# A change to a kernel

A Trainium2 kernel in Tile. Each change is traced through the code before it is run; then its result is given, and at the end why.

## The inputs

From the reference program:

~~~python
D_MODEL = 1024
BATCH = 1
SEQ = 2048
DEPTH = 2
N_EVEN = (DEPTH + 1) // 2
N_ODD = DEPTH // 2
DN_ALPHA = (2.0 * DEPTH) ** 0.25
DN_BETA = (8.0 * DEPTH) ** -0.25
RNN_WIDTH = D_MODEL // 2
RNN_HEADS = 8
RNN_HEAD_DIM = RNN_WIDTH // RNN_HEADS
CONV_WIDTH = 4
RG_C = 8.0
MLA_HEADS = 8
MLA_NOPE = 64
MLA_ROPE = 32
MLA_V = 64
MLA_Q_RANK = D_MODEL // 4
MLA_KV_RANK = D_MODEL // 8
MLA_WIDTH = MLA_HEADS * MLA_V
ROPE_THETA = 10000.0
Q_BLOCK = 128
AB_WIDTH = RNN_WIDTH + MLA_WIDTH
AB_IN = RNN_WIDTH + AB_WIDTH + MLA_Q_RANK + MLA_KV_RANK + MLA_ROPE
SSD_INNER = 2 * D_MODEL
SSD_HEAD_DIM = 64
SSD_HEADS = SSD_INNER // SSD_HEAD_DIM
SSD_GROUPS = 4
SSD_STATE = 128
SSD_CHUNK = 128
SSD_CONV_DIM = SSD_INNER + 2 * SSD_GROUPS * SSD_STATE
SSD_IN = SSD_INNER + SSD_CONV_DIM + SSD_HEADS
kernel_name = "hybrid_rglru_mla_ssd_deepnorm"
~~~

The reference program's inputs, by name, type and shape:

~~~text
x: float32 [1, 2048, 1024]
positions: int32 [1, 2048]
ab_w_in: float32 [1, 1024, 1952]
ab_conv_w: float32 [1, 4, 512]
ab_conv_b: float32 [1, 512]
ab_gate_a_w: float32 [1, 8, 64, 64]
ab_gate_a_b: float32 [1, 512]
ab_gate_x_w: float32 [1, 8, 64, 64]
ab_gate_x_b: float32 [1, 512]
ab_lambda: float32 [1, 512]
mla_q_norm: float32 [1, 256]
mla_kv_norm: float32 [1, 128]
mla_w_uq: float32 [1, 256, 768]
mla_w_ukv: float32 [1, 128, 1024]
ab_w_out: float32 [1, 1024, 1024]
ab_ln_g: float32 [1, 1024]
ab_ln_b: float32 [1, 1024]
ssd_w_in: float32 [1, 1024, 5152]
ssd_conv_w: float32 [1, 4, 3072]
ssd_conv_b: float32 [1, 3072]
ssd_dt_bias: float32 [1, 32]
ssd_a_log: float32 [1, 32]
ssd_d: float32 [1, 32]
ssd_norm: float32 [1, 2048]
ssd_w_out: float32 [1, 2048, 1024]
ssd_ln_g: float32 [1, 1024]
ssd_ln_b: float32 [1, 1024]
~~~

## The kernel

This version passes the check below. Parts that the changes do not touch are left out, as marked.

~~~python
import math
from contextlib import ExitStack
import concourse.bass as bass
import concourse.tile as tile
from concourse import mybir
F32 = mybir.dt.float32
F32R = mybir.dt.float32r
I32 = mybir.dt.int32
AF = mybir.ActivationFunctionType
ALU = mybir.AluOpType
AX = mybir.AxisListType
P = 128
SEQ = 2048
DM = 1024
CH = 512
NCH = SEQ // CH
KB = DM // P
NT = SEQ // P
ALPHA = (2.0 * 2) ** 0.25
NEG = -2.0 ** 100
SCALE = 96 ** -0.5
C_ID, C_TRI, C_ONE = 0, 128, 256
C_FREQ, C_PH, C_TURN = 384, 416, 448
# ... lines 24 to 30 stand in the diff
VB = 2
SP, F1, F2 = 4, 6, 3
VISITS = ([(t, (0,)) for t in range(F1 + F2)] + [(t, (1,)) for t in range(F1 + F2)]
          + [(t, (0, 1)) for t in range(F1 + F2, NT)])
XS = (2, 3, 6, 7, 8, 9, 4, 5, 0, 1)
class K:
    def __init__(self, tc, A, out, dbg=None):
        self.tc, self.nc, self.A, self.out, self.dbg = tc, tc.nc, A, out, dbg or {}
        self.defer = []
        self.unit = 0
    def later(self, lag, fn):
        self.defer.append((self.unit + lag, fn))
    def tick(self):
        self.unit += 1
        while True:
            due = [d for d in self.defer if d[0] <= self.unit]
            if not due:
                return
            d = due[0]
            self.defer.remove(d)
            d[1]()
    def flush(self):
        while self.defer:
            self.tick()
    def flush_of(self, *names):
        while True:
# ... lines 57 to 61 left out
    def load_at(self, at, slot, src, lag=3, eng=None, rows=None):
        nc, box = self.nc, []
        eng = eng or (nc.vector, nc.gpsimd)
        def read():
            st = self.stp.tile([P, 1024], F32, tag="st", name="st")
            nc.sync.dma_start(out=st, in_=src)
            box.append(st)
        def split():
            dst = self.W[:, slot] if isinstance(slot, int) else slot
            hi, lo = dst[:, 0:1024], dst[:, 1024:2048]
            if rows is not None:
                for k in range(2):
                    h, w = slice(512 * k, 512 * k + 512), rows[:, k:k + 1]
                    nc.scalar.activation(out=hi[:, h], in_=box[0][:, h], func=AF.Copy, scale=w)
                    nc.vector.scalar_tensor_tensor(out=lo[:, h], in0=box[0][:, h], scalar=w, in1=hi[:, h].bitcast(F32),
                                                   op0=ALU.mult, op1=ALU.subtract)
                return
            if eng[0] is nc.vector:
                nc.scalar.copy(hi, box[0])
            else:
                nc.gpsimd.tensor_scalar(out=hi, in0=box[0], scalar1=1.0, scalar2=0.0, op0=ALU.mult, op1=ALU.add)
            for k in range(2):
                h = slice(512 * k, 512 * k + 512)
                self.lo(eng[k], lo[:, h], box[0][:, h], hi[:, h])
        self.later(at + lag, split)
        if at:
            self.later(at, read)
# ... lines 89 to 91 left out
        return self.pp.tile([P, 512], F32, tag="ps", name="ps")
    def lo(self, eng, out, src, hi):
        eng.tensor_tensor(out=out, in0=src, in1=hi.bitcast(F32), op=ALU.subtract)
    def mm3(self, ps, terms):
        n = len(terms)
        for i, ((ah, al), (bh, bl)) in enumerate(terms):
            if i and i % 4 == 0:
                self.tick()
            self.nc.tensor.matmul(ps, ah, bh, start=(i == 0), stop=False)
            self.nc.tensor.matmul(ps, ah, bl, start=False, stop=False)
            self.nc.tensor.matmul(ps, al, bh, start=False, stop=(i == n - 1))
    def load_w(self, slot, src):
        nc = self.nc
        st = self.stp.tile([P, 1024], F32, tag="st", name="st")
        nc.sync.dma_start(out=st, in_=src)
        hi, lo = self.W[:, slot, 0:1024], self.W[:, slot, 1024:2048]
        nc.scalar.copy(hi, st)
        self.lo(nc.gpsimd, lo, st, hi)
    def ktile(self, idx):
        i = idx % self.nring
        t = self.ring[:, i, :] if i < 10 else self.W[:, (i - 10) // 2, (i % 2) * 1024:(i % 2) * 1024 + 1024]
        return t[:, 0:512], t[:, 512:1024]
    def run(self):
        nc, tc, A = self.nc, self.tc, self.A
        with ExitStack() as ctx:
            dp = ctx.enter_context(tc.tile_pool(name="dram", bufs=1, space=bass.MemoryType.DRAM))
            core = ctx.enter_context(tc.tile_pool(name="core", bufs=1))
            ctx.enter_context(tc.manual_schedule())
            self.W = core.tile([P, 10, 2048], F32R, name="W")
            self.core = core
            self.stp = ctx.enter_context(tc.tile_pool(name="stp", bufs=2))
# ... lines 123 to 129 left out
            D = self.D = {}
            D["y0"] = dp.tile([NT, P, KB, P], F32, name="d_y0")
            D["sg"] = dp.tile([4, P, SEQ], F32, name="d_sg")
            D["kr"] = dp.tile([NCH, P, 2, 512], F32R, name="d_kr")
            D["q"] = dp.tile([8, NCH, P, 512], F32, name="d_q")
            D["k"] = dp.tile([4, NCH, P, 2, 512], F32R, name="d_k")
            D["x1"] = dp.tile([SEQ, DM], F32, name="d_x1")
            D["x1T"] = dp.tile([NCH, P, KB, 2, 512], F32R, name="d_x1T")
            D["li"] = dp.tile([len(GROUPS), 512], F32, name="d_li")
            D["cs"] = dp.tile([NT, 32, P], F32, name="d_cs")
            D["tab"] = dp.tile([NCH, 4, P, 4, 5, 8], F32, name="d_tab")
            D["y1"] = dp.tile([NT, P, 16, P], F32, name="d_y1")
            self.pp = ctx.enter_context(tc.tile_pool(name="ps", bufs=8, space=bass.MemoryType.PSUM))
# ... lines 143 to 163 left out
    def xdma(self, c, kp):
        if kp in (0, 2) or self.xall:
            st = self.xsp.tile([P, 2, 512], F32, tag="xs", name="xs", bufs=1 + self.xall)
        else:
            st = self.stp.tile([P, 2, 512], F32, tag="st", name="st")
        self.nc.sync.dma_start(out=st, in_=self.A["xT"][c % NCH, :, 2 * kp:2 * kp + 2, :])
        return st
    def xsplit(self, c, kp, st):
        nc = self.nc
        for j in range(2):
            hi, lo = self.xk(c, 2 * kp + j)
            (nc.vector.tensor_copy if j and kp == 3 else nc.scalar.copy)(hi, st[:, j])
            self.lo(nc.vector if j else nc.gpsimd, lo, st[:, j], hi)
    def xk(self, c, kb):
        return self.ktile(self.xbase + c * KB + kb)
    def wblk(self, slot, kb):
        w = self.W[:, slot, :]
        return w[:, kb * 128:kb * 128 + 128], w[:, 1024 + kb * 128:1024 + kb * 128 + 128]
    def layer0(self):
        nc, tc, A = self.nc, self.tc, self.A
# ... lines 184 to 205 left out
        with ExitStack() as c2:
            self.at = c2.enter_context(tc.tile_pool(name="at", bufs=1))
            self.prp = lambda: c2.enter_context(tc.tile_pool(name="pr", bufs=2))
            self.phase_attn()
            self.flush()
    def chunk_units(self, c, units, more, done=0):
        nxt = {}
        for u, fn in enumerate(units):
# ... lines 214 to 219 left out
            fn()
# ... lines 221 to 223 left out
    def phase_a1(self):
        nc, A, p, v = self.nc, self.A, self.a1, self.nc.vector
        wab = p.tile([P, 4, 2, 2, 128], F32R, name="wab")
        gst = [p.tile([P, 2, 512], F32, tag="aa", name="aa", bufs=2)[:, 0] for _ in range(2)]
        for st in gst:
            nc.gpsimd.memset(st, 0.0)
        ws = self.stp.tile([P, 1024], F32, tag="st", name="st")
        xs = [p.tile([P, 2, 512], F32, tag=k, name=k, bufs=2) for k in ("xc", "r", "ig", "hh")]
        for kp in range(4):
            if kp < 2:
                nc.sync.dma_start(out=ws[:, 512 * kp:512 * kp + 512], in_=A["wA"][0][:, 512 * kp:512 * kp + 512])
            nc.sync.dma_start(out=xs[kp], in_=A["xT"][0, :, 2 * kp:2 * kp + 2, :])
        for kp in range(4):
            if kp < 2:
                hi, lo = (self.W[:, 2, 1024 * i + 512 * kp:1024 * i + 512 * kp + 512] for i in range(2))
                nc.scalar.copy(hi, ws[:, 512 * kp:512 * kp + 512])
                self.lo(v, lo, ws[:, 512 * kp:512 * kp + 512], hi)
            self.xsplit(0, kp, xs[kp])
        self.load_w(3, A["wA"][1])
# ... lines 243 to 264 left out
        def load_gates():
            for n, nm in enumerate(("rga", "rgx")):
                st = gst[n].rearrange("p (k n) -> p k n", k=4)
                nc.scalar.copy(wab[:, :, n, 0, :], st)
                self.lo(v, wab[:, :, n, 1, :], st, wab[:, :, n, 0, :])
        self.later(GT, load_gates)
        def mask():
            nc.scalar.copy(self.im[:, 0], self.ident)
            nc.scalar.copy(self.im[:, 1], ns)
# ... lines 274 to 278 left out
        def pair(c, q):
# ... lines 280 to 283 left out
            def conv(j, ps):
# ... lines 285 to 289 left out
                nc.scalar.activation(out=o, in_=ps, func=AF.Identity, scale=w(3), bias=v0[:, V_CB + b:V_CB + b + 1])
                for k in range(3):
                    d = 3 - k
                    for dst, src in ((o[:, d:], ps[:, :512 - d]), (o[:, :d], halo[:, b, k:])):
                        v.scalar_tensor_tensor(out=dst, in0=src, scalar=w(k), in1=dst, op0=ALU.mult, op1=ALU.add)
                v.tensor_copy(halo[:, b], ps[:, 509:512])
                def split():
                    hl = p.tile([P, 2, 512], F32R, tag="hl", name="hl", bufs=2)
                    nc.scalar.copy(hl[:, 0], o)
                    self.lo(v, hl[:, 1], o, hl[:, 0])
                    self.later(GL, lambda: gates(j, hl))
                self.later(2, split)
            def gates(j, hl):
                b = 2 * q + j
                for n, (k, vb) in enumerate((("r", V_BA), ("ig", V_BX))):
                    ps = self.psum()
                    self.mm3(ps, [((wab[:, b, n, 0], wab[:, b, n, 1]), (hl[:, 0], hl[:, 1]))])
# ... lines 307 to 312 left out
            def tail1():
                a, r, ig, xc = (T[k] for k in ("aa", "r", "ig", "xc"))
                for j in range(2):
                    b = 2 * q + j
                    nc.scalar.activation(out=a[:, j], in_=r[:, j], func=AF.Exp, scale=ca[:, b:b + 1])
                for j in range(2):
                    b = 2 * q + j
                    nc.scalar.activation(out=r[:, j], in_=r[:, j], func=AF.Tanh, scale=nca[:, b:b + 1])
                for j in range(2):
                    nc.gpsimd.tensor_tensor(out=ig[:, j], in0=ig[:, j], in1=xc[:, j], op=ALU.mult)
            def tail2():
# ... lines 324 to 326 left out
                for j in range(2):
                    v.scalar_tensor_tensor(out=r[:, j], in0=a[:, j], scalar=1.0, in1=r[:, j],
                                           op0=ALU.add, op1=ALU.mult)
                    nc.gpsimd.tensor_tensor(out=ig[:, j], in0=ig[:, j], in1=r[:, j], op=ALU.mult)
            def tail3():
                a, h, ig, sg = (T[k] for k in ("aa", "hh", "ig", "sg"))
                for j in range(2):
                    b = 2 * q + j
                    v.tensor_tensor_scan(out=h[:, j], data0=a[:, j], data1=ig[:, j],
                                         initial=carry[:, b:b + 1], op0=ALU.mult, op1=ALU.add)
# ... lines 337 to 343 left out
            def unit(j, gate):
                u = q * 4 + gate * 2 + j
                if c == 0 and u < 6:
                    nw = (0, 1, 4, 5, 2, 3, 6, 7)[u + 2]
                    self.load_at(0, 2 + nw, A["wA"][nw], 2)
                if c == NCH - 1 and u >= 4:
# ... lines 350 to 360 left out
        for c in range(NCH):
            self.chunk_units(c, pair(c, 0) + pair(c, 1), True)
    def load_wc(self, s, at=1):
        nc = self.nc
        box = []
        def read():
            st = self.stp.tile([P, 2, 416], F32, tag="st", name="st")
            nc.sync.dma_start(out=st, in_=self.A["wC"][:, 2 * s:2 * s + 2, :])
            box.append(st)
        def split():
            w = self.W[:, (4, 5, 8, 9)[s], 0:1664].rearrange("p (h k n) -> p h k n", h=2, k=2)
            nc.scalar.copy(w[:, 0], box[0])
            for k, eng in enumerate((nc.vector, nc.gpsimd)):
                self.lo(eng, w[:, 1, k], box[0][:, k], w[:, 0, k])
        self.later(at + 2, split)
        self.later(at, read)
    def wc(self, kb):
        w = self.W[:, (4, 5, 8, 9)[kb // 2], 0:1664].rearrange("p (h k n) -> p h k n", h=2, k=2)
        return w[:, 0, kb % 2], w[:, 1, kb % 2]
    def a2_gate(self, b, c):
        ps = self.psum()
        self.mm3(ps, [(self.wblk((2, 3, 6, 7)[b], kb), self.xk(c, kb)) for kb in range(KB)])
# ... lines 383 to 387 left out
    def a2_begin(self):
        self.xbase = NCH * KB
# ... lines 390 to 397 left out
        for b in range(4):
            self.a2_first.append(self.a2_gate(b, 0))
            self.tick()
    def phase_a2(self):
        nc, A, p, v0, v = self.nc, self.A, self.a2, self.v0, self.nc.vector
        for b in range(4):
            self.a2_gate_post(b, 0, self.a2_first[b])
        self.cT = [self.ctp.tile([P, 2, 3, 512], F32R, name=f"cT{c}") for c in range(NCH)]
        self.wkv = self.ctp.tile([P, 2, 1024], F32R, name="wkv")
        self.rope = self.ctp.tile([P, NT, 64], F32, name="rope")
        def table():
# ... lines 409 to 415 left out
            v.tensor_tensor(out=k, in0=k, in1=row(C_TURN), op=ALU.add)
            v.tensor_scalar(out=k, in0=k, scalar1=12582912.0, scalar2=None, op0=ALU.add)
            v.tensor_scalar(out=k, in0=k, scalar1=-12582912.0, scalar2=None, op0=ALU.add)
            for cw in (6.28125, 0.0019340515136718750, 1.2556659e-06):
                v.scalar_tensor_tensor(out=ang, in0=k, scalar=-cw, in1=ang, op0=ALU.mult, op1=ALU.add)
            v.tensor_tensor(out=ang, in0=ang, in1=row(C_PH), op=ALU.add)
            v.tensor_scalar(out=ang, in0=ang, scalar1=-3.1415925, scalar2=3.1415925, op0=ALU.max, op1=ALU.min)
            self.later(3, lambda: sines(ang))
        def sines(ang):
# ... lines 425 to 427 left out
            nc.gpsimd.tensor_scalar(out=rope[:, :, 16:32], in0=rope[:, :, 0:16], scalar1=1.0, scalar2=0.0, op0=ALU.mult, op1=ALU.add)
            nc.gpsimd.tensor_scalar(out=rope[:, :, 32:48], in0=rope[:, :, 48:64], scalar1=-1.0, scalar2=0.0, op0=ALU.mult, op1=ALU.add)
# ... lines 430 to 432 left out
        def ctile(c, t):
            ps = self.psum()
            terms = []
            for kb in range(KB):
                hi, lo = self.xk(c, kb)
                terms.append(((hi[:, t * 128:t * 128 + 128], lo[:, t * 128:t * 128 + 128]), self.wc(kb)))
            self.mm3(ps[:, 0:416], terms)
            def post():
# ... lines 441 to 444 left out
                nc.gpsimd.tensor_scalar(out=s[:, 2:3], in0=s[:, 0:1], scalar1=1.0 / 256, scalar2=1e-6, op0=ALU.mult, op1=ALU.add)
                nc.gpsimd.tensor_scalar(out=s[:, 3:4], in0=s[:, 1:2], scalar1=1.0 / 128, scalar2=1e-6, op0=ALU.mult, op1=ALU.add)
                nc.gpsimd.tensor_tensor(out=s[:, 0:2], in0=s[:, 2:4], in1=self.half[:, 0:1].to_broadcast([P, 2]), op=ALU.pow)
                def norm():
                    nc.scalar.activation(out=cn[:, 0:256], in_=ps[:, 0:256], func=AF.Copy, scale=s[:, 0:1])
                    nc.scalar.activation(out=cn[:, 256:384], in_=ps[:, 256:384], func=AF.Copy, scale=s[:, 1:2])
                    nc.scalar.copy(cn[:, 384:416], ps[:, 384:416])
                def turn():
# ... lines 453 to 457 left out
                    v.tensor_tensor(out=cn[:, 384:512].rearrange("p (a b) -> p a b", a=4),
                                    in0=kk[:, 0:1].to_broadcast([P, 4, 32]), in1=kk[:, 1:2].to_broadcast([P, 4, 32]), op=ALU.add)
                self.later(1, norm)
                self.later(3 if c else 5, turn)
                self.later(5 if c else 8, lambda: post2(cn))
            def post2(cn):
# ... lines 464 to 468 left out
                lo = self.cT[c][:, 1, :, t * 128:t * 128 + 128]
                nc.scalar.copy(hi, p3[:, 0:3])
                self.lo(v, lo, p3[:, 0:3], hi)
                kr = self.W[:, 4 + t % 2, 1664:1920].rearrange("p (s n) -> p s n", s=2)
                nc.scalar.copy(kr[:, 0], p3[:, 3])
                self.lo(v, kr[:, 1], p3[:, 3], kr[:, 0])
# ... lines 475 to 477 left out
        for c in range(NCH):
            gs = [lambda b=b: gate(b, c) for b in range(4)] if c else []
            cs = [lambda t=t: ctile(c, t) for t in range(4)]
            self.chunk_units(c, gs + cs if c else [lambda: None] + cs, c + 1 < NCH, 0 if c else DONE)
            if c == 1:
                self.load_scaled(self.wkv[:, 0], self.wkv[:, 1], A["wkv"], v0[:, V_KN:V_KN + 1], 4)
    def load_scaled(self, dst_hi, dst_lo, src, g, lag):
        nc = self.nc
        st = self.stp.tile([P, 1024], F32, tag="st", name="st")
        nc.sync.dma_start(out=st, in_=src)
        def split():
            nc.gpsimd.tensor_scalar(out=st, in0=st, scalar1=g, scalar2=0.0, op0=ALU.mult, op1=ALU.add)
            nc.scalar.copy(dst_hi, st)
            self.lo(nc.gpsimd, dst_lo, st, dst_hi)
        self.later(lag, split)
# ... lines 493 to 495 left out
    def qkv_begin(self):
        nc, A, v = self.nc, self.A, self.nc.vector
        vv = self.W[:, 0:8, :].rearrange("p (a b) (k n) -> p a b k n", b=2, n=128)
        cT = self.cT
        self.cnt = 0
        def vunit(tt):
# ... lines 502 to 506 left out
            def post():
                for b in range(2):
                    hi = vv[:, :, b, tt, 64 * b:64 * b + 64]
                    lo = vv[:, :, b, tt, 64 - 64 * b:128 - 64 * b]
                    nc.scalar.copy(hi, p4[:, :, b])
                    self.lo(v, lo, p4[:, :, b], hi)
            self.later(1, post)
        def kunit(pr, c):
            ps = self.psum()
            self.mm3(ps, [((self.wkv[:, 0, pr * 128:pr * 128 + 128], self.wkv[:, 1, pr * 128:pr * 128 + 128]),
                           (cT[c][:, 0, 2], cT[c][:, 1, 2]))])
            def post():
                hl = self.stage()
                nc.scalar.copy(hl[:, 0], ps)
                self.lo(v, hl[:, 1], ps, hl[:, 0])
                nc.sync.dma_start(out=self.D["k"][pr, c].bitcast(F32), in_=hl.bitcast(F32))
            self.later(1, post)
        for kb in range(2):
            self.load_scaled(self.W[:, 8 + kb, 0:1024], self.W[:, 8 + kb, 1024:2048], A["wq"][:, kb, :],
                             self.v0[:, V_QN + kb:V_QN + kb + 1], 12 + 4 * kb)
        for c in range(NCH):
# ... lines 528 to 534 left out
    def phase_qkv(self):
        nc, p = self.nc, self.a3
        cT, D = self.cT, self.D
        T = {}
        def factors(c):
# ... lines 540 to 543 left out
            for e in range(2):
                nc.scalar.activation(out=t[64 * e:64 * e + 64], in_=pt[0:64], func=AF.Copy, scale=SCALE)
        def qunit(h, c):
            ps = self.psum()
            w = lambda s, kb: self.W[:, 8 + kb, s * 1024 + h * 128:s * 1024 + h * 128 + 128]
            self.mm3(ps, [((w(0, kb), w(1, kb)), (cT[c][:, 0, kb], cT[c][:, 1, kb])) for kb in range(2)])
            def post():
# ... lines 551 to 553 left out
                nc.scalar.activation(out=qf[o], in_=ps[o], func=AF.Copy, scale=SCALE)
# ... lines 555 to 559 left out
        for n, (pr, c, e) in enumerate(GROUPS):
            if n < 8:
                self.attn_kv(n)
            qunit(2 * pr + e, c)
# ... lines 564 to 571 left out
    def load_k(self, pr, kc, e):
        r = slice(64 * e, 64 * e + 64)
        self.nc.sync.dma_start(out=self.ring[r, 4 * e + kc, :].bitcast(F32),
                               in_=self.D["k"][pr, kc, r].bitcast(F32).rearrange("p s n -> p (s n)"))
    def attn_kv(self, i):
        kc, e = divmod(i, 2)
        r = slice(64 - 64 * e, 128 - 64 * e)
        self.nc.sync.dma_start(out=self.ring[r, 4 * e + kc, :].bitcast(F32),
                               in_=self.D["kr"][kc, r].bitcast(F32).rearrange("p s n -> p (s n)"))
        self.load_k(0, kc, e)
    def load_q(self, n):
        pr, c, e = GROUPS[n]
        self.qst[n] = self.stp.tile([P, 512], F32, tag="st", name="st")
        self.nc.sync.dma_start(out=self.qst[n], in_=self.D["q"][2 * pr + e, c])
    def split_q(self, n):
        nc, st, t = self.nc, self.qst.pop(n), self.ring[:, 8 + n % 2, :]
        nc.gpsimd.tensor_scalar(out=t[:, 0:512], in0=st, scalar1=1.0, scalar2=0.0, op0=ALU.mult, op1=ALU.add)
        self.lo(nc.gpsimd, t[:, 512:1024], st, t[:, 0:512])
    def phase_attn(self):
        nc, A, p, v = self.nc, self.A, self.at, self.nc.vector
        vv = self.W[:, 0:8, :].rearrange("p h (k n) -> p h k n", n=128)
        ring, D = self.ring, self.D
        N = len(GROUPS)
        im = self.im
        ptx = p.tile([P, 2, 1024], F32R, name="ptx")
        g, li, y = (p.tile([P, 512], F32, name=k) for k in ("g", "li", "y"))
        half = lambda e: slice(64 * e, 64 * e + 64)
        mx = [p.tile([P, 12], F32, name=f"mx{i}") for i in range(6)]
        sms = [p.tile([P, 8], F32, name=f"ls{i}") for i in range(4)]
        prp = self.prp()
        prob, sums, accs = {}, {}, {}
        ready, flow = [], []
        def scores(n, i):
# ... lines 605 to 611 stand in the diff
            ls = sums[n]
            def bank(kc):
                nw = 512 if kc < c else 128 * (i + 1)
                ps = self.psum()
                k = ring[:, 4 * e + kc, :]
                nc.tensor.matmul(ps[:, 0:nw], qh, k[:, 0:nw], start=True, stop=False)
                nc.tensor.matmul(ps[:, 0:nw], qh, k[:, 512:512 + nw], start=False, stop=False)
                nc.tensor.matmul(ps[:, 0:nw], ql, k[:, 0:nw], start=False, stop=kc < c)
# ... lines 620 to 631 stand in the diff
                        trans()
                    prob[n] = prp.tile([P, 7424], F32, tag="pr", name="pr")
                ps, nw = banks[b]
# ... lines 635 to 641 stand in the diff
            def total():
                if c:
# ... lines 644 to 652 stand in the diff
            i0 = max(0, kb - 4 * c)
            ps = self.psum()
            for i in range(i0, 4):
                o = 512 * c * i + 64 * i * (i + 1) + kb * 128
                nc.tensor.transpose(ps[:, i * 128:i * 128 + 128], prob[n][:, o:o + 128], self.ident)
            self.cnt += 1
            k = self.cnt % 6
            hl = self.W[:, 8 + k // 2, k % 2 * 1024:k % 2 * 1024 + 1024] if k < 4 else ptx[:, k - 4]
            hl = hl.rearrange("p (s n) -> p s n", s=2)
            w = slice(128 * i0, 512)
            self.later(TL, lambda: nc.scalar.copy(hl[:, 0, w], ps[:, w]))
            self.later(TL + 1, lambda: self.lo(v, hl[:, 1, w], ps[:, w], hl[:, 0, w]))
            flow.append((n, kb, hl, w))
            if kb == 4 * c + 3:
                prob[n] = None
            if len(flow) > LAG:
                pv()
            self.tick()
        def pv():
            n, kb, hl, w = flow.pop(0)
            pr, c, e = GROUPS[n]
# ... lines 674 to 679 stand in the diff
            for s in range(2):
                nc.tensor.matmul(acc[:, w], vv[:, 2 * pr + e, kb], hl[:, s, w],
                                 start=(kb == 0 and s == 0), stop=(kb == nkb - 1 and s == 1))
            if kb == nkb - 1:
                r, o = half(e), half(1 - e)
                def copy():
                    nc.scalar.copy(y[r], acc[o])
                    nc.gpsimd.tensor_tensor(out=g[r], in0=g[r], in1=li[r], op=ALU.mult)
                def add():
                    v.tensor_tensor(out=y[r], in0=y[r], in1=acc[r], op=ALU.add)
# ... lines 690 to 700 stand in the diff
            for i, s in enumerate(su):
                s()
                self.tick()
                if i == 1 and n + 1 < N:
                    self.split_q(n + 1)
                if i == 2 and n + 2 < N:
                    self.load_q(n + 2)
# ... lines 708 to 734 stand in the diff
                trans()
            else:
# ... lines 737 to 744 stand in the diff
            self.tick()
        for hf in range(2):
            self.out0_mm(ps[hf], 0, hf, 4, 8)
            self.tick()
    def out0_load(self, tt):
        self.nc.sync.dma_start(out=self.ring[:, 6 + tt % 4, :].bitcast(F32),
                               in_=self.D["y0"][tt].rearrange("p k n -> p (k n)"))
    def out0_split(self, tt):
        nc, r = self.nc, 2 * (tt % 3)
        src = self.ring[:, 6 + tt % 4, :].bitcast(F32)
        nc.scalar.copy(self.ring[:, r, :], src)
        for k, eng in enumerate((nc.vector, nc.gpsimd)):
            h = slice(512 * k, 512 * k + 512)
            self.lo(eng, self.ring[:, r + 1, h], src[:, h], self.ring[:, r, h])
    def out0_mm(self, ps, tt, half, k0, k1):
        r, n0 = 2 * (tt % 3), half * 512
        for kb in range(k0, k1):
            ah, al = (self.ring[:, r + s, kb * 128:kb * 128 + 128] for s in range(2))
            bh, bl = self.W[:, kb, n0:n0 + 512], self.W[:, kb, 1024 + n0:1536 + n0]
            self.nc.tensor.matmul(ps, ah, bh, start=(kb == 0), stop=False)
            self.nc.tensor.matmul(ps, ah, bl, start=False, stop=False)
            self.nc.tensor.matmul(ps, al, bh, start=False, stop=(kb == KB - 1))
    def phase_out0(self, p):
        nc, A, D = self.nc, self.A, self.D
        gb = p.tile([P, 2, DM], F32, name="gb", bufs=1)
        nc.sync.dma_start(out=gb, in_=A["ln0"].partition_broadcast(P))
        xs = {}
# ... lines 772 to 775 left out
        def unit(tt, half):
# ... lines 777 to 783 left out
            def post():
                x, s = xs[tt]
                self.residual(x, s, ps, half)
                if half:
                    self.later(1, lambda: scale(x, s))
            self.later(2, post)
            def scale(x, s):
                self.layernorm(x, s, gb)
                nc.sync.dma_start(out=D["x1"][tt * P:tt * P + P, :], in_=x)
                self.later(4, lambda: turn(x))
            def turn(x):
                c, t = divmod(tt, 4)
                st = []
                for hf in range(2):
# ... lines 798 to 804 left out
                    nc.scalar.copy(f, p3)
                    nc.scalar.copy(o[:, :, 0], p3)
                    self.lo(nc.gpsimd, o[:, :, 1], f, o[:, :, 0])
                    st.append(o)
# ... lines 809 to 812 left out
        for tt in range(NT):
            if tt + 1 < NT:
                load_x(tt + 1)
            if 0 < tt and tt + 1 < NT:
                self.later(1, lambda tt=tt: self.out0_split(tt + 1))
            if 0 < tt and tt + 3 < NT:
                self.later(2, lambda tt=tt: self.out0_load(tt + 3))
# ... lines 820 to 828 left out
    def dt_setup(self, p):
        nc, A = self.nc, self.A
        self.wdt = p.tile([P, KB, 64], F32R, name="wdt", bufs=1)
        st = self.stp.tile([P, KB, 32], F32, tag="st", name="st")
        nc.sync.dma_start(out=st, in_=A["wdt"])
        nc.scalar.copy(self.wdt[:, :, 0:32], st)
        self.lo(nc.vector, self.wdt[:, :, 32:64], st, self.wdt[:, :, 0:32])
# ... lines 836 to 838 left out
    def dt_tile(self, p, tt, xt):
        nc = self.nc
        c, t = divmod(tt, 4)
        ps = self.psum()
        for kb in range(KB):
# ... lines 844 to 849 left out
        def post():
            nc.scalar.copy(d, ps[0:64, 0:128])
            self.later(2, turn)
        def turn():
            pt = self.psum()
            nc.tensor.transpose(pt[:, 0:64], d, self.ident[0:64, 0:64])
            def add():
                o = dr[:, t]
                nc.vector.tensor_tensor(out=o, in0=pt[:, 0:32], in1=self.dtv[:, 0], op=ALU.add)
                nc.vector.tensor_tensor(out=o, in0=o, in1=pt[:, 32:64], op=ALU.add)
                if t == 3:
                    self.dt_chunk(p, c, dr)
            self.later(1, add)
        self.later(1, post)
    def dt_chunk(self, p, c, dr):
        nc, D = self.nc, self.D
# ... lines 866 to 887 left out
        def turn():
# ... lines 889 to 892 left out
            nc.scalar.copy(ct, pt[0:32])
# ... lines 894 to 898 left out
        self.later(6, turn)
    def wslot(self, s):
        return s if s < 4 else (8, 9, 4, 5, 6, 7)[s - 4]
    def ssd_weights(self):
        A = self.A
        for s, at in ((6, 1), (7, 1), (8, 4), (9, 5), (0, 7), (1, 8), (2, 10), (3, 11)):
            self.load_at(at, self.wslot(s), A["w1"][0, s])
    def xslot(self, n, kb):
        return self.ring[:, XS[(KB * n + kb) % 10], :]
    def load_xk(self, n, *kbs):
        for kb in kbs:
            self.nc.sync.dma_start(out=self.xslot(n, kb).bitcast(F32),
                                   in_=self.D["x1T"][n % NCH, :, kb].bitcast(F32).rearrange("p s n -> p (s n)"))
    def phase_ssd(self, ctx):
        self.nring = 10
        nc, A, pc, D, v = self.nc, self.A, self.l1c, self.D, self.nc.vector
# ... lines 915 to 920 left out
        N = 4 * NCH
        xslot, load_xk = self.xslot, self.load_xk
        zw = lambda kb, s: self.W[:, kb // 2, s * 1024 + (kb % 2) * 512:s * 1024 + (kb % 2) * 512 + 512]
        G, S = {}, {}
        def table(n):
            g, c = divmod(n, NCH)
            t = S[n]["tab"] = p.tile([P, 4, 5, 8], F32, tag="tab", name="tab", bufs=2)
            nc.sync.dma_start(out=t, in_=D["tab"][c, g])
        def conv(g, u, ps, o):
            b = blk(g, 6 + u if u < 4 else u)
            w = lambda k: vec[:, b, k:k + 1]
            nc.scalar.activation(out=o, in_=ps, func=AF.Identity, scale=w(3), bias=w(4))
            def taps():
                for k in range(3):
                    d = 3 - k
                    for dst, src in ((o[:, d:], ps[:, :512 - d]), (o[:, :d], halo[:, u, k:])):
                        v.scalar_tensor_tensor(out=dst, in0=src, scalar=w(k), in1=dst, op0=ALU.mult, op1=ALU.add)
# ... lines 938 to 948 left out
        def post(n, s, ps):
            g, c = divmod(n, NCH)
            st = S[n]
# ... lines 952 to 954 left out
            elif s >= 6:
# ... lines 956 to 961 left out
        def pair(n, ss, mid=None, free=None):
            us = [(s, self.psum(), list(terms(n, s))) for s in ss]
            def block(ps, tm, k):
                (ah, al), (bh, bl) = tm[k]
                nc.tensor.matmul(ps, ah, bh, start=(k == 0), stop=False)
                nc.tensor.matmul(ps, ah, bl, start=False, stop=False)
                nc.tensor.matmul(ps, al, bh, start=False, stop=(k == KB - 1))
# ... lines 969 to 993 left out
        def step(n, j, t0):
            g, c = divmod(n, NCH)
            tt = 4 * c + j
            first, last = tt == 0, tt == NT - 1
            tok = slice(j * 128, j * 128 + 128)
            R = {}
            def prep():
                if j == 0:
                    table(n)
                R["t"] = [S[n]["tab"][:, j, i] for i in range(5)]
                e = p.tile([P, 8, 128], F32, tag="e", name="e", bufs=2)
                nc.sync.dma_start(out=e, in_=D["cs"][tt, 8 * g:8 * g + 8].partition_broadcast(P))
                R["e"] = e
            def expo():
                dt, cs, ecs, dd, cd = R["t"]
                e = R["e"]
                for hd in range(8):
                    nc.scalar.activation(out=e[:, hd], in_=e[:, hd], func=AF.Relu, scale=-1.0, bias=cs[:, hd:hd + 1])
                nc.scalar.activation(out=e, in_=e, func=AF.Exp, scale=-1.0)
            def turn():
                st = S[n]
                px = R["px"] = self.psum()
                for u in range(4):
                    nc.tensor.transpose(px[:, u * 128:u * 128 + 128], st["x", u][:, tok], self.ident)
                pb = R["pb"] = self.psum()
                nc.tensor.transpose(pb[:, 0:128], st["B"][:, tok], self.ident)
                nc.tensor.matmul(pb[:, 128:256], st["B"][:, tok], st["C"][:, tok], start=True, stop=True)
            def spread():
                dt, cs, ecs, dd, cd = R["t"]
                px, pb = R["px"], R["pb"]
                xs = R["xs"] = p.tile([P, 512], F32, tag="xs", name="xs")
                if not last:
                    t1 = R["t1"] = p.tile([P, 512], F32, tag="t1", name="t1")
                    v.tensor_tensor(out=bc(t1), in0=bc(px), in1=hb(dd), op=ALU.mult)
                bh = R["bh"] = p.tile([P, 2, 128], F32R, tag="bh", name="bh")
                nc.scalar.copy(bh[:, 0], pb[:, 0:128])
                cbm = p.tile([P, 128], F32, tag="cbm", name="cbm")
                v.tensor_tensor(out=cbm, in0=pb[:, 128:256], in1=cst[:, C_TRI:C_TRI + 128], op=ALU.mult)
                self.lo(v, bh[:, 1], pb[:, 0:128], bh[:, 0])
                xf = R["xf"] = p.tile([P, 512], F32, tag="xf", name="xf")
                v.tensor_tensor(out=bc(xf), in0=bc(px), in1=hb(dt), op=ALU.mult)
                v.tensor_tensor(out=R["e"], in0=R["e"],
                                in1=cbm.rearrange("p (o n) -> p o n", o=1).to_broadcast([P, 8, 128]), op=ALU.mult)
                if not first:
                    ch = R["ch"] = p.tile([P, 2, 128], F32R, tag="ch", name="ch")
                    nc.scalar.copy(ch[:, 0], S[n]["C"][:, tok])
                    self.lo(nc.gpsimd, ch[:, 1], S[n]["C"][:, tok], ch[:, 0])
                v.tensor_tensor(out=bc(xs), in0=bc(px), in1=hb(dsk[:, 8 * g:8 * g + 8]), op=ALU.mult)
            def split():
                if not last:
                    xd = R["xd"] = p.tile([P, 2, 512], F32R, tag="xd", name="xd")
                    nc.scalar.copy(xd[:, 0], R["t1"])
                    self.lo(v, xd[:, 1], R["t1"], xd[:, 0])
# ... lines 1047 to 1053 stand in the diff
                    for r in (slice(0, 64), slice(64, 128)):
                        nc.tensor.matmul(py[r, o], e[:, r], xf[:, o], start=True, stop=True)
                if not first:
# ... lines 1057 to 1062 stand in the diff
            def state():
                if first:
                    v.tensor_copy(h, R["pst"])
                elif not last:
                    v.tensor_tensor(out=h, in0=h, in1=R["pst"], op=ALU.add)
                y = R["y"] = p.tile([P, 512], F32, tag="y", name="y", bufs=2)
                if first:
                    v.tensor_tensor(out=y, in0=R["xs"], in1=R["py"], op=ALU.add)
                else:
                    v.tensor_tensor(out=bc(y), in0=bc(R["po"]), in1=hb(R["t"][2]), op=ALU.mult)
                    v.tensor_tensor(out=y, in0=y, in1=R["py"], op=ALU.add)
                    nc.gpsimd.tensor_tensor(out=y, in0=y, in1=R["xs"], op=ALU.add)
                if not last:
                    hl = G["hl"] = p.tile([P, 2, 512], F32R, tag="hl", name="hl")
                    nc.scalar.copy(hl[:, 0], h)
                    self.lo(v, hl[:, 1], h, hl[:, 0])
                nc.gpsimd.tensor_tensor(out=y, in0=y, in1=S[n]["z", j], op=ALU.mult)
            def norm():
                y = R["y"]
                q = R["q"] = p.tile([P, 4], F32, tag="q", name="q", bufs=2)
                j2 = R["e"][:, 0:4].rearrange("p k n -> p (k n)")
                nc.scalar.activation(out=j2, in_=y, func=AF.Square, accum_out=q[:, 0:1])
                nc.gpsimd.tensor_scalar(out=q[:, 1:2], in0=q[:, 0:1], scalar1=1.0 / 512, scalar2=1e-6, op0=ALU.mult, op1=ALU.add)
                nc.gpsimd.tensor_tensor(out=q[:, 2:3], in0=q[:, 1:2], in1=self.half[:, 0:1], op=ALU.pow)
            def scale():
                nc.scalar.activation(out=R["y"], in_=R["y"], func=AF.Copy, scale=R["q"][:, 2:3])
            def back():
                y = R["y"]
                pt = R["pt"] = self.psum()
# ... lines 1092 to 1102 stand in the diff
            self.flush_of("phase_out0", "dt_")
            self.o0.close()
            p = ctx.enter_context(self.tc.tile_pool(name="l1", bufs=1))
            dsk = p.tile([P, 32], F32, name="dsk")
            nc.sync.dma_start(out=dsk, in_=A["dsk"].partition_broadcast(P))
            h = p.tile([P, 512], F32, name="h")
        def unit_order(n):
            if n == 0:
                return [4, 5, 6, 7, 8, 9, 0, 1, 2, 3]
            if n == N - 1:
                return [0, 1, 6, 7, 2, 8, 3, 4, 9, 5]
            return [4, 5, 6, 7, 8, 0, 1, 2, 3, 9] if n % NCH == 0 else [4, 5, 0, 6, 1, 7, 2, 8, 3, 9]
        for n in range(N):
            g, c = divmod(n, NCH)
            S[n] = {}
            if n:
                for j in range(4):
                    step(n - 1, j, 5 + 5 * j)
            if c == NCH - 1 and g + 1 < 4:
                for s, at in ((4, 1), (5, 2), (6, 6), (7, 10), (8, 14), (0, 16), (1, 19), (2, 21), (3, 24), (9, 26)):
                    self.load_at(at, self.wslot(s), A["w1"][g + 1, s])
            if n == N - 1:
                self.out1_weights()
            if c == 0:
                self.later(4, lambda: v.memset(halo, 0.0))
            order = unit_order(n)
            for i in range(0, 10, 2):
                more, mid, free = n + 1 < N, None, None
# ... lines 1131 to 1140 left out
        for j in range(4):
            step(N - 1, j, 5 + SP * j)
        self.out1_first()
    def out1_weights(self):
        self.o1w = {}
        self.nw = self.core.tile([P, 16], F32, name="nw")
        self.nc.sync.dma_start(out=self.nw, in_=self.A["nw"])
        for k, (sl, at) in enumerate(((4, 5), (5, 8), (6, 9), (0, 12), (1, 13), (2, 15), (3, 16), (8, 18), (9, 19), (7, 21))):
            self.o1w[k] = self.W[:, sl]
            self.load_at(at, sl, self.A["wo1"][k], rows=self.nw[:, 2 * (k % 8):2 * (k % 8) + 2])
# ... lines 1151 to 1156 left out
    def out1_split(self, i):
        nc = self.nc
        for q in range(2):
            src, (hi, lo) = self.ring[:, q].bitcast(F32), self.out1_slots(i, q)
            nc.scalar.copy(hi, src)
            self.lo(nc.gpsimd if q else nc.vector, lo, src, hi)
    def out1_mm(self, i, half):
        ps = self.psum()
# ... lines 1165 to 1167 left out
        for kb in range(16):
# ... lines 1169 to 1172 left out
            bh, bl = w[:, m0:m0 + 512], w[:, 1024 + m0:1536 + m0]
            self.nc.tensor.matmul(ps, ah, bh, start=(kb == 0), stop=False)
            self.nc.tensor.matmul(ps, ah, bl, start=False, stop=False)
            self.nc.tensor.matmul(ps, al, bh, start=False, stop=(kb == 15))
# ... lines 1177 to 1179 left out
    def out1_left(self, i, pool, tag, bufs):
        nc, tt = self.nc, VISITS[i][0]
# ... lines 1182 to 1184 left out
        ps = self.out1_mm(i, 0)
        def post():
            nc.vector.scalar_tensor_tensor(out=x, in0=x, scalar=ALPHA, in1=ps, op0=ALU.mult, op1=ALU.add)
            nc.sync.dma_start(out=rows, in_=x)
        self.later(2, post)
    def out1_first(self):
        for i in range(F1):
            self.out1_left(i, self.stp, "st", 2)
    def phase_out1(self):
        nc, A, D = self.nc, self.A, self.D
        with ExitStack() as c1:
# ... lines 1196 to 1202 left out
            for k in range(6):
                self.o1w[10 + k] = w2[:, k]
                self.load_at((0, 0, 3, 4, 6, 7)[k], w2[:, k], A["wo1"][10 + k], rows=self.nw[:, 4 + 2 * k:6 + 2 * k])
            gb = p.tile([P, 2, DM], F32, name="gb1", bufs=1)
            nc.sync.dma_start(out=gb, in_=A["ln1"].partition_broadcast(P))
            def post(tt, half, ps, only):
# ... lines 1209 to 1212 left out
                if half:
                    self.later(1, lambda: scale(tt, x, s))
            def scale(tt, x, s):
# ... lines 1216 to 1233 left out
    def residual(self, x, s, ps, half):
# ... lines 1235 to 1237 left out
        nc.vector.scalar_tensor_tensor(out=xh, in0=xh, scalar=ALPHA, in1=ps, op0=ALU.mult, op1=ALU.add)
        self.statistics(x, s, half)
    def statistics(self, x, s, half):
        nc = self.nc
        nc.vector.bn_stats(out=s[:, 6 * half:6 * half + 6], in_=x[:, half * 512:half * 512 + 512])
        if half:
            nc.vector.bn_aggr(out=s[:, 12:14], in_=s[:, 0:12])
            nc.gpsimd.tensor_scalar(out=s[:, 14:15], in0=s[:, 13:14], scalar1=1.0, scalar2=1e-5, op0=ALU.mult, op1=ALU.add)
            nc.gpsimd.tensor_tensor(out=s[:, 15:16], in0=s[:, 14:15], in1=self.half[:, 0:1], op=ALU.pow)
    def layernorm(self, x, s, gb, h=slice(0, DM), eng=None):
# ... lines 1248 to 1250 left out
        if eng:
            eng.tensor_tensor(out=x, in0=x, in1=gb[:, 1, h], op=ALU.add)
            return
        for k, eng in enumerate((nc.vector, nc.gpsimd)):
            h = slice(512 * k, 512 * k + 512)
            eng.tensor_tensor(out=x[:, h], in0=x[:, h], in1=gb[:, 1, h], op=ALU.add)
    def softplus(self, z, src):
# ... lines 1258 to 1262 left out
        nc.vector.tensor_scalar(out=t, in0=e, scalar1=2.0, scalar2=None, op0=ALU.add)
# ... lines 1264 to 1266 left out
        nc.vector.tensor_scalar(out=t, in0=q, scalar1=2.0 / 17, scalar2=2.0 / 15, op0=ALU.mult, op1=ALU.add)
        for n in (13, 11, 9, 7, 5, 3, 1):
            nc.vector.tensor_tensor(out=t, in0=t, in1=q, op=ALU.mult)
            nc.vector.tensor_scalar(out=t, in0=t, scalar1=2.0 / n, scalar2=None, op0=ALU.add)
        nc.vector.tensor_tensor(out=t, in0=t, in1=e, op=ALU.mult)
        nc.vector.scalar_tensor_tensor(out=o, in0=src, scalar=0.0, in1=t, op0=ALU.max, op1=ALU.add)
# ... lines 1273 to 1286 left out
def arrange(inp):
# ... lines 1288 to 1292 left out
    o["xT"] = c(g["x"][0].T.reshape(KB, P, NCH, CH).transpose(2, 1, 0, 3))
# ... lines 1294 to 1310 left out
    o["wo0"] = c(g["ab_w_out"][0].reshape(KB, P, DM))
# ... lines 1312 to 1322 left out
    o["nw"] = c(g["ssd_norm"][0].reshape(16, P).T)
# ... lines 1324 to 1343 left out
~~~

## The check

Each version is built for the chip and then run in the instruction-level simulator with its race detector on. The run must end, and the outputs must be finite and agree with the reference within bounds. A version can fail by a data race, a semaphore race, a deadlock, NaN or inf, wrong values, a read of memory that it has not written, or a refusal by the build. The simulator fills memory that was never written with NaN and refuses most reads of bytes that still belong to an earlier tile. Tile gives a tile its slot at its first write; tiles of one tag take their slots in the order in which the code first writes them, while other ready work may be reordered; a deadlock over slots is found when the kernel is built. The race detector takes semaphore waits and drains, with what follows from them, as order. Queue order serves between TensorE's matmuls and transposes, except in the row-tile case below; on another engine it does not order a compute instruction's write after an earlier compute instruction's read, whatever the distance. It also counts as data races, when nothing orders them, two engines on one PSUM bank and 32-partition quadrant, reads included; two matmuls from different row tiles of one tiling mode into one bank and quadrant; and two Pool instructions in which different Q7 cores both read or both write the same 16 partitions, the cores being counted from each operand's start partition. A wait on an engine's compute instruction covers its earlier compute instructions. Most reads of SBUF or PSUM bytes last written under another tensor's name are refused, padding included.

## Change 1, to the kernel above

~~~diff
--- before.py
+++ after.py
@@ -24,7 +24,7 @@
 NCST = 480
 V_CW, V_CB, V_BA, V_BX, V_LAM, V_QN, V_KN = 0, 16, 20, 24, 28, 32, 34
 NV0 = 35
-GROUPS = [(pr, c, e) for pr in range(4) for c in ((0, 1, 2, 3) if pr % 2 else (3, 2, 1, 0)) for e in range(2)]
+GROUPS = [(pr, c, e) for pr in range(4) for c in (3, 2, 1, 0) for e in range(2)]
 EL, TL, LAG, SLACK = 3, 1, 5, 4
 GL, GT, RT = 3, 3, 5
 DONE, AT, ST, LA = 3, 1, 2, 2
@@ -605,7 +605,7 @@
             pr, c, e = GROUPS[n]
             q = ring[:, 8 + n % 2, :]
             qh, ql = q[:, i * 128:i * 128 + 128], q[:, 512 + i * 128:512 + i * 128 + 128]
-            m, banks = mx[(4 * n + i) % 6], []
+            m, banks = mx[(4 * n + i) % 6], {}
             nm = m[:, 4:5] if c else m[:, 0:1]
             if i == 0:
                 sums[n] = sms[n % 4]
@@ -620,12 +620,12 @@
                 if kc == c:
                     nc.tensor.matmul(ps[:, nw - 128:nw], im[:, 0], im[:, 1], start=False, stop=True)
                 v.tensor_reduce(out=m[:, kc:kc + 1], in_=ps[:, 0:nw], axis=AX.X, op=ALU.max, negate=True)
-                banks.append((ps, nw))
-                if kc == c:
+                banks[kc] = ps, nw
+                if kc == 0:
                     if c:
                         v.tensor_reduce(out=nm, in_=m[:, 0:c + 1], axis=AX.X, op=ALU.min)
                     for b in range(c + 1):
-                        self.later(b + EL, lambda b=b: expo(b))
+                        self.later(b + EL, lambda b=b: expo(c - b))
             def expo(b):
                 if n not in prob:
                     while ready and ready[0][0] < n - 1:
@@ -635,7 +635,7 @@
                 o = 512 * c * i + 64 * i * (i + 1) + 512 * b
                 acc = m[:, 6 + b:7 + b] if c else ls[:, i:i + 1]
                 nc.scalar.activation(out=prob[n][:, o:o + nw], in_=ps[:, 0:nw], func=AF.Exp, bias=nm, accum_out=acc)
-                if b == c:
+                if b == 0:
                     if i == 3:
                         ready.extend((n, kb) for kb in range(4 * c + 4))
                     self.later(1, total)
@@ -644,9 +644,9 @@
                     v.tensor_reduce(out=ls[:, i:i + 1], in_=m[:, 6:7 + c], axis=AX.X, op=ALU.add)
                 if i == 3:
                     v.reciprocal(out=ls[:, 4:8], in_=ls[:, 0:4])
-                    nc.sync.dma_start(out=D["li"][n].rearrange("(i p) -> p i", p=P), in_=ls[:, 4:8])
                     sums.pop(n)
-            return [lambda kc=kc: bank(kc) for kc in range(c + 1)]
+                    self.later(1, lambda: nc.sync.dma_start(out=D["li"][n].rearrange("(i p) -> p i", p=P), in_=ls[:, 4:8]))
+            return [lambda kc=kc: bank(kc) for kc in range(c, -1, -1)]
         def trans():
             n, kb = ready.pop(0)
             pr, c, e = GROUPS[n]
@@ -674,6 +674,7 @@
             nkb = 4 * c + 4
             if kb == 0:
                 accs[n] = self.psum()
+            if kb == nkb - 2:
                 nc.sync.dma_start(out=li[half(e)], in_=D["li"][n].partition_broadcast(64))
                 nc.sync.dma_start(out=g[half(e)], in_=D["sg"][pr, half(e), c * 512:c * 512 + 512])
             acc = accs[n]
@@ -690,11 +691,13 @@
                     accs.pop(n)
                 def fin():
                     nc.gpsimd.tensor_tensor(out=y[r], in0=y[r], in1=g[r], op=ALU.mult)
+                def store():
                     nc.sync.dma_start(out=D["y0"][4 * c:4 * c + 4, r, 4 + pr, :].rearrange("t p n -> p t n"),
                                       in_=y[r].rearrange("p (t n) -> p t n", n=P))
                 self.later(1, copy)
                 self.later(2, add)
                 self.later(3, fin)
+                self.later(5, store)
         for n in range(N):
             pr, c, e = GROUPS[n]
             su = [b for i in range(4) for b in scores(n, i)]
@@ -708,27 +711,28 @@
                 for _ in range(-(-len(ready) // (len(su) - i + SLACK))):
                     trans()
             if pr < 3:
-                if pr % 2 == 0:
-                    self.load_k(pr + 1, c, e)
-                elif c == 3:
-                    for kc in range(NCH):
-                        self.load_k(pr + 1, kc, e)
+                self.load_k(pr + 1, c, e)
             k = n - (N - 8)
             if 0 <= k < 6:
                 self.load_at(0, k, A["wo0"][k], 7, (nc.gpsimd, nc.gpsimd))
-        k, old = 0, True
+        k, old, ws = 0, True, []
+        def last_w(i):
+            nc.scalar.copy(self.W[:, 6 + i, 0:1024], ws[i])
+            self.lo(v, self.W[:, 6 + i, 1024:2048], ws[i], self.W[:, 6 + i, 0:1024])
         while ready or flow or any(d[1].__qualname__.endswith("expo") for d in self.defer):
-            if k == 2:
+            if k == 0:
+                for i in range(2):
+                    ws.append(self.stp.tile([P, 1024], F32, tag="st", name="st"))
+                    nc.sync.dma_start(out=ws[i], in_=A["wo0"][6 + i])
+            if k == 1:
                 for tt in range(4):
                     self.out0_load(tt)
             if old and k > 3 and not any(x[0] < N - 1 for x in ready + flow):
                 old = False
-                self.load_w(6, A["wo0"][6])
-            if k == 8:
+                self.later(2, lambda: last_w(0))
+            if k == 7:
                 self.out0_split(0)
-                st = self.stp.tile([P, 1024], F32, tag="st", name="st")
-                nc.sync.dma_start(out=st, in_=A["wo0"][7])
-            if k == 10:
+            if k == 9:
                 self.out0_split(1)
             k += 1
             if ready:
@@ -737,8 +741,9 @@
                 if flow:
                     pv()
                 self.tick()
-        nc.scalar.copy(self.W[:, 7, 0:1024], st)
-        self.lo(v, self.W[:, 7, 1024:2048], st, self.W[:, 7, 0:1024])
+        if old:
+            last_w(0)
+        last_w(1)
         ps = self.out0_ps = [self.psum(), self.psum()]
         for hf in range(2):
             self.out0_mm(ps[hf], 0, hf, 0, 4)
@@ -1047,7 +1052,7 @@
                     if not first:
                         nc.gpsimd.tensor_tensor(out=bc(h), in0=bc(h), in1=hb(R["t"][4]), op=ALU.mult)
             def products():
-                bh, ch, xd, xf, hl = (R.get(k) for k in ("bh", "ch", "xd", "xf", "hl"))
+                ch, xf = R.get("ch"), R["xf"]
                 py = R["py"] = self.psum()
                 for k in range(8):
                     o, e = slice(k * 64, k * 64 + 64), R["e"][:, k]
@@ -1057,6 +1062,8 @@
                     hl = G["hl"]
                     po = R["po"] = self.psum()
                     self.mm3(po, [((ch[:, 0], ch[:, 1]), (hl[:, 0], hl[:, 1]))])
+            def products2():
+                bh, xd = R["bh"], R.get("xd")
                 if not last:
                     pst = R["pst"] = self.psum()
                     self.mm3(pst, [((bh[:, 0], bh[:, 1]), (xd[:, 0], xd[:, 1]))])
@@ -1092,11 +1099,13 @@
                 for u in range(4):
                     nc.tensor.transpose(pt[:, u * 128:u * 128 + 128], y[:, u * 128:u * 128 + 128], self.ident)
             def store():
-                o = p.tile([P, 512], F32, tag="yo", name="yo", bufs=2)
+                o = R["o"] = p.tile([P, 512], F32, tag="yo", name="yo", bufs=2)
                 nc.scalar.copy(o, R["pt"])
+            def write():
+                o = R["o"]
                 nc.sync.dma_start(out=D["y1"][tt, :, 4 * g:4 * g + 4].rearrange("p k n -> p (k n)"), in_=o)
-            for at, fn in ((-4, prep), (-1, expo), (0, turn), (0, spread), (2, split), (4, products), (4, state),
-                           (6, norm), (8, scale), (10, back), (10, store)):
+            for at, fn in ((-4, prep), (-1, expo), (0, turn), (0, spread), (2, split), (4, products), (5, products2), (5, state),
+                           (6, norm), (8, scale), (10, back), (10, store), (12, write)):
                 self.later(t0 + at, fn)
         def open_l1():
             nonlocal p, h, dsk
~~~

### Trace

1. The diff, hunk by hunk.
- `GROUPS`: every `pr` now walks `c` as 3, 2, 1, 0. This touches ring K slots, `prob`, and the order of `D["y0"]` writes.
- `scores`: `banks` becomes a dict, and banks are made and read from `kc = c` down to 0. The `D["li"]` write moves one tick later.
- `pv`: the `li` and `g` loads move from kb 0 to kb `nkb - 2`. The `y0` store splits off from `fin`, at lag 5.
- The K reload becomes `load_k(pr + 1, c, e)` for every `pr`.
- Tail: `ws` takes two `st` tiles at k 0, `out0_load` moves to k 1, the splits to k 7 and 9, and `last_w` is new.
- `step`: `products2` splits off. It and `state` run at lag 5 instead of 4, and the output DMA goes to lag 12.

2. Descending banks. For c = 3, `range(c, -1, -1)` gives kc 3, 2, 1, 0. At kc 0 the `min` over `m[:, 0:4]` has all four columns. `self.later(b + EL, lambda b=b: expo(c - b))` then runs expo 3, 2, 1, 0 at lags 3 to 6. Bank 3 is written three score units before the last bank and read first, the same lifetime as bank 0 had before. The offset `512 * c * i + 64 * i * (i + 1) + 512 * b` does not depend on order. `if b == 0` is now the last expo, so `ready.extend` and `total` follow every accumulator column. For c = 0, `nm` is `m[:, 0:1]`, written by the only bank. This closes.

3. K reload. Is a chunk replaced while still needed? After group (pr, c, e), the remaining groups of that e have smaller c and read only kc below c. Slot `4 * e + c` is therefore free. Group (pr+1, 3, 0) reads chunks 3, 2, 1, 0, and chunk 0 was issued after (pr, 0, 0), one group earlier. This closes.

4. `li` timing. With c = 0, the last expo extends `ready`, `total` follows one tick later and the `li` DMA one tick after that. The `li` read is at kb 2, and `pv` starts only with more than `LAG` = 5 entries in `flow` or in the drained tail. Each `trans` ticks, and the four transposes of the group come first. The write precedes the read. `y[r]` is rewritten by the next group of the same e, at least eight `pv` calls later, while `store` is at lag 5. This closes.

5. Tail `st` tiles. The last `load_at` (k = 5) comes after group 29, with its split at lag 7. Groups 30 and 31 tick at least 4 + 4 = 8 times, and `split_q(31)` ran in group 30. Both slots are free in program order when `ws` takes them. `last_w(0)` writes `W[:, 6]`, head 6, after no entry below N - 1 remains. `last_w(1)` writes head 7 after the loop. This closes.

6. Tail `y0` reads. `if k == 1: for tt in range(4): self.out0_load(tt)` reads `D["y0"][0..3]` whole, all eight k columns. Who writes column 7 of those rows? Column `4 + pr` with pr = 3 and rows `4 * c : 4 * c + 4` with c = 0 are written by groups 30 and 31. Group 31's expos run at lag 3, so its fourth row is not exponentiated when the tail starts, and all its transposes fall in the tail. Its last `pv` is many iterations past k = 1, and `self.later(5, store)` is later still. The load precedes the write in program order, so nothing makes it wait. Formerly the last groups had c = 3, rows 12 to 15. Partitions 64 to 127 of column 7, at least, are read unwritten. This is a certain fault once the run gets there: NaN from unwritten DRAM.

7. `step` with spacing 5, as used in the main loop: `step(n - 1, j, 5 + 5 * j)`. State of step j falls at t0 + 5, the same tick as turn and spread of step j + 1. `tick` takes the first due entry in list order, and step j was appended first, so `products2` and `state` of j precede `spread` of j + 1. This closes.

8. `step` with spacing `SP` = 4, used at the end: `step(N - 1, j, 5 + SP * j)`. The t0 values are 5, 9, 13, 17.
- Step 0: products at 9, products2 and state at 10.
- Step 1: turn and spread at 9.
So `spread` of step 1 is written one tick before `products2` and `state` of step 0. Before the change both were at 9, and list order put step 0 first.

9. Which single-slot tiles cross? Pool `l1` has `bufs=1`, and `xs` and `bh` name no `bufs`.
- `xs`: step 1's `v.tensor_tensor(out=bc(xs), ...)` on Vector at tick 9 needs the slot of step 0's `xs`. With g = 3, c = 3, step 0 has tt = 12, so `first` is false. The last reader of step 0's `xs` is `nc.gpsimd.tensor_tensor(out=y, in0=y, in1=R["xs"], op=ALU.add)` in `state` at tick 10.
- That gpsimd add needs `y`, made by `v.tensor_tensor(out=bc(y), in0=bc(R["po"]), ...)` and the `py` add, both on Vector at tick 10.

10. Is it a cycle? Vector's program order places step 1's `xs` write before step 0's `y` writes. The `xs` write waits for the gpsimd read, which waits for the `y` writes, which stand behind the `xs` write in the same Vector stream. The Trainium skill (PSUM page) gives the VectorE queue as strict FIFO, so the chip cannot step around it. Only a builder reordering those Vector instructions would avoid it, and `tc.manual_schedule()` points to the written order being kept.

11. `bh` has the same inversion. Step 1's Scalar copy into `bh` at 9 waits for step 0's `mm3(pst, ...)` at 10 on TensorE. That matmul needs only step 0's `xd` and `bh` and a PSUM bank, so by itself it need not close a cycle. `xd` is rewritten at t0 + 6, after products2. `hl` from state 0 at 10 is read by products 1 at 13. `h` is scaled by split 1 at 11, after state 0. These close.

12. Weighing. Two faults stand. The slot cycle on `xs` in the last four steps is found when the kernel is built, before any data flows. The early `y0` load would appear only in the simulator, as a read of unwritten DRAM turning into NaN. Either way a pass is very unlikely. The build comes first, so the forecast is a deadlock, with the `y0` read next if the builder happens to reorder the Vector work.

Verdict before the run: it deadlocks (chance of passing: 3 in 100).

### Result

The version deadlocked.

~~~text
DeadlockException: Deadlock detected!
Tile xs_21997 (needed by I-22011, InstTensorTensor from kernel.py::1046) is waiting for a slot of tag 'xs' (without tag= or offset=, a tile's tag is its name) of pool 'l1' (bufs=1); all of that tag's slots are held by xs_21874.
Tile e_22012 (needed by I-22013, InstDMACopy from kernel.py::1010) is waiting for a slot of tag 'e' (without tag= or offset=, a tile's tag is its name) of pool 'l1' (bufs=2); all of that tag's slots are held by e_21735, e_21889.
If the tiles on a line above must be live at the same time, raise bufs= for their tag or give some of them another tag.
  line 1349, in kernel: with _tile.TileContext(nc) as tc:
~~~

## Trying a fix

Steps 8 to 10 found it: `xs_21874` is step 0's, I-22011 step 1's Vector write at tick 9; `e_22012` is step 2's `prep`, behind `e_21735` and `e_21889`. The last four steps need `state` at lag 4. Step 6's unwritten `y0` needs mending too: pr 3 is to end with c = 3 again.

~~~diff
--- before.py
+++ after.py
@@ -25,5 +25,5 @@
 V_CW, V_CB, V_BA, V_BX, V_LAM, V_QN, V_KN = 0, 16, 20, 24, 28, 32, 34
 NV0 = 35
-GROUPS = [(pr, c, e) for pr in range(4) for c in (3, 2, 1, 0) for e in range(2)]
+GROUPS = [(pr, c, e) for pr in range(4) for c in ((0, 1, 2, 3) if pr == 3 else (3, 2, 1, 0)) for e in range(2)]
 EL, TL, LAG, SLACK = 3, 1, 5, 4
 GL, GT, RT = 3, 3, 5
@@ -1105,5 +1105,6 @@
                 o = R["o"]
                 nc.sync.dma_start(out=D["y1"][tt, :, 4 * g:4 * g + 4].rearrange("p k n -> p (k n)"), in_=o)
-            for at, fn in ((-4, prep), (-1, expo), (0, turn), (0, spread), (2, split), (4, products), (5, products2), (5, state),
+            lag = 4 if n == N - 1 else 5
+            for at, fn in ((-4, prep), (-1, expo), (0, turn), (0, spread), (2, split), (4, products), (lag, products2), (lag, state),
                            (6, norm), (8, scale), (10, back), (10, store), (12, write)):
                 self.later(t0 + at, fn)
~~~

With lag 4, step 0's `products2` and `state` run at tick 9 and stand before step 1's `spread` in the list, so `xs` and `bh` are released in order, with no extra space. Rows 0 to 3 of `y0` are complete after groups 24 and 25, long before the tail reads them. The K reload still finds its slots free. The remaining risk is a hidden race or deadlock in the rewritten attention tail or in left-out lines. Chance of passing: 77 in 100.

The patched version passed the check.

The run confirms that both edits together build and pass; the patched version was not run on a chip. The `lag` edit cures the slot cycle, and gives up the extra tick of `products2` and `state` in the last four steps. The `GROUPS` edit gives up the descending walk for `pr` 3. Its fault never reached the simulator, and no run tested that edit alone, so its need rests on step 6.

## Why change 1 failed

The rule comes from the check: a tile takes its slot at its first write, and a tag with `bufs=1` has one slot, so all readers of the old tile must be able to run before the next tile's first write. Before the change `state` stood at lag 4; at the shared tick, list order put it ahead of step 1's `spread`.

For `y0` the rule is that a load waits only for writes that precede it in program order. The old walk for `pr` 3 ended with c = 3, rows 12 to 15, and so protected the tail's early load of rows 0 to 3.

On a chip. The build stops while the instructions are being ordered, so no program exists and nothing reaches a chip.

The trace in hindsight. Steps 8 to 10 decided it, and the message confirms the `xs` cycle. The second fault, in step 6, was not run: the build stopped first. The patched version lacks it, since for `pr` 3 it walks `c` as 0, 1, 2, 3. Step 10 rested on `tc.manual_schedule()` keeping Vector's written order; the result supports that.

To carry over. When a stage of a software-pipelined step is moved to a later lag, compare its new tick, for every tag it still reads, with the first write that needs the same slot again: the next step's for a tag with one slot, the one after that for a tag with two, where each step writes one tile of the tag. Use the smallest spacing between steps, here `SP` = 4 and not the main loop's 5. A crossing alone is only a wait, as with `bh` in step 11; it is a deadlock when the old tile's reader in turn waits for work that stands behind the new write. When a loop's order changes, check also which rows its last rounds write and who reads them early.
